# A change to a kernel

A Trainium2 kernel in raw Bass. Each change is traced through the code before it is run; then its result is given, and at the end why.

## The inputs

From the reference program:

~~~python
D_MODEL = 2048
BATCH = 1
SEQ = 256
DEPTH = 1
PLE_DIM = 256
ATTN_HEADS = 16
ATTN_KV_HEADS = 4
ATTN_HEAD_DIM = 64
ATTN_GROUP = ATTN_HEADS // ATTN_KV_HEADS
ATTN_Q_WIDTH = ATTN_HEADS * ATTN_HEAD_DIM
ATTN_KV_WIDTH = ATTN_KV_HEADS * ATTN_HEAD_DIM
WINDOW = 128
ATTN_BLOCK = 128
ROPE_THETA = 10000.0
HGRN_WIDTH = D_MODEL // 2
HGRN_EXPAND = 128
HGRN_HEADS = HGRN_WIDTH // HGRN_EXPAND
HGRN_DK = HGRN_EXPAND
HGRN_DV = HGRN_WIDTH // HGRN_HEADS
HGRN_CHUNK = 64
D_FF = ((8 * D_MODEL + 3 * 256 - 1) // (3 * 256)) * 256
RMS_EPS = 1e-6
IN_SIZES = (ATTN_Q_WIDTH, ATTN_KV_WIDTH, ATTN_KV_WIDTH,
            HGRN_HEADS * HGRN_DK, HGRN_HEADS * HGRN_DK, HGRN_HEADS * HGRN_DV, HGRN_HEADS * HGRN_DV,
            D_MODEL, D_MODEL)
IN_WIDTH = sum(IN_SIZES)
HEAD_DIM = 128
N_HEADS_A = 8
N_HEADS_B = 8
MIX_WIDTH = (N_HEADS_A + N_HEADS_B) * HEAD_DIM
KV_RANK = 256
IDX_HEADS = 16
IDX_DIM = 64
TOPK_MAX = 256
N_BUCKETS = 32
MAX_DISTANCE = 128
D_FF_2 = 5632
EPS = 1e-6
def setup_inputs(seed=0):
    out = dict(first_inputs(seed))
    for name, value in second_inputs(seed + 1).items():
        if name != "x":
            out[name + "_2"] = value
    return out
def setup_inputs(seed=0):
    import zlib
    import numpy as np
    out = dict(_drawn_inputs(seed))
    spreads = {}
    factors = {'hgrn_gnorm': 3.204,
     'g_mix_post': 3.331,
     'g_ffn_pre': 3.302,
     'g_ffn_post': 4.448,
     'g_ple_pre': 8.0,
     'g_ple_post': 4.571,
     'kv_norm_g_2': 8.0,
     'fgate_b_2': 64.0,
     'norm1_g_2': 5.098,
     'norm2_g_2': 8.0,
     'conv_b_2': 7.944,
     'final_g_2': 7.93}
    for name, (base, spread) in spreads.items():
        noise = np.random.default_rng([zlib.crc32(name.encode()), seed]).standard_normal(out[name].shape)
        drawn = base * np.exp(spread * noise) if base else spread * noise
        out[name] = __import__('jax').numpy.asarray(drawn.astype(out[name].dtype))
    for name, factor in factors.items():
        out[name] = (out[name] * factor).astype(out[name].dtype)
    return out
~~~

## The kernel

This version passes the check below. Parts that the changes do not touch are left out, as marked.

~~~python
from contextlib import ExitStack
import numpy as np
import concourse.bass as bass
from concourse import mybir
F32 = mybir.dt.float32
F32R = mybir.dt.float32r
U8 = mybir.dt.uint8
I32 = mybir.dt.int32
ALU = mybir.AluOpType
ACT = mybir.ActivationFunctionType
AX = mybir.AxisListType
P = 128
T = 256
D = 2048
NC = D // P
DFF = 5632
NF = DFF // P
UT = 8
UW = UT * P
RAW = 4
SPL = 3
LOOK = 2
# ... lines 23 to 29 left out
LEVELS = [64, 32, 16, 8, 4, 2, 1]
# ... lines 31 to 33 left out
    at, out = 0, {}
# ... lines 35 to 60 left out
def block2_columns():
# ... lines 62 to 69 left out
    m[64:80] = range(BIW, BIW + 16)
    m[96:104] = range(FB, FB + 8)
# ... lines 72 to 110 stand in the diff
        for i in range(8):
            mix2 += [("w_in_2", (name, i), c) for c in range(NC)]
            if name == "bq":
                mix2 += [("w_uk_2", i, c) for c in range(2)]
# ... lines 115 to 123 left out
class Queue:
    def __init__(self, sem):
        self.sem, self.items, self.count, self.seen = sem, [], 0, {}
    def waits(self, waits):
        need = {}
        def walk(w):
            if w is None:
                return
            if isinstance(w, list):
                for x in w:
                    walk(x)
                return
            s, v = w
            if v > self.seen.get(id(s), 0):
                self.seen[id(s)] = v
                need[id(s)] = (s, v)
        walk(list(waits))
        return list(need.values())
    def __call__(self, fn, *waits, mark=True):
        need = self.waits(waits)
        if mark:
            self.count += 1
        self.items.append((need, fn, (self.sem, 1) if mark else None))
        return (self.sem, self.count) if mark else None
    def dma(self, fn, sem, *waits):
        self.items.append((self.waits(waits), fn, (sem, 16)))
# ... lines 150 to 158 left out
        self.ap, self.free, self.held = ap, [], False
# ... lines 160 to 162 left out
    def next(self):
        self.n += 1
        return self.slots[(self.n - 1) % len(self.slots)]
# ... lines 166 to 168 left out
        for _ in self.slots:
# ... lines 170 to 175 left out
        s.held, s.free = False, free
class Later:
    r = None
def program(nc, d, out):
    ctx = ExitStack()
    with ctx:
# ... lines 182 to 185 left out
        pe, act, dve, pool, sp = (Queue(sem(n)) for n in ("s_pe", "s_act", "s_dve", "s_pool", "s_sp"))
        raw = sb("raw", [P, RAW, UW])
        hi = sb("hi", [P, SPL, UW], F32R)
        lo = sb("lo", [P, SPL, UW], F32R)
        X = sb("X", [P, NC, T])
        XS = sb("XS", [P, NC, 2 * T], F32R)
        HS = sb("HS", [P, 16, 2 * T], F32R)
        prm = sb("prm", [P, NPRM])
        cst = sb("cst", [P, NCST])
        lvl = sb("lvl", [P, len(LEVELS) + 1, P], U8)
# ... lines 196 to 200 left out
        small = sb("small", [P, 96])
        ARENA = 14848
        arena = sb("arena", [P, ARENA])
        banks = [ctx.enter_context(nc.psum_tensor(f"bank{i}", [P, 512], F32)) for i in range(8)]
        W = Ring([b[:, :] for b in banks[0:3]])
        S = [Slot(b[:, :]) for b in banks[3:8]]
# ... lines 207 to 214 left out
        def col(name, i=0, rows=slice(0, P)):
            a = PCOL[name][0] + i
            return prm[rows, a:a + 1]
        def const(name, a=0, b=None, rows=slice(0, P)):
            lo_, hi_ = CCOL[name]
            return cst[rows, lo_ + a:(hi_ if b is None else lo_ + b)]
        ident = const("ident")
        ones = const("ones", 0, P)
        def load(queue, name, dst, src, *waits):
            s = sem(name)
            queue.dma(lambda e: e.dma_start(dst, src), s, *waits)
            return (s, 16)
        def tt(o, a, b, op):
            return lambda e: e.tensor_tensor(o, a, b, op)
        def stt(o, a, s, b, op0, op1):
            return lambda e: e.scalar_tensor_tensor(out=o, in0=a, scalar=s, in1=b, op0=op0, op1=op1)
        def ts(o, a, s1, s2, op0, op1=None):
            if op1 is None:
                return lambda e: e.tensor_scalar(o, a, s1, None, op0)
            return lambda e: e.tensor_scalar(o, a, s1, s2, op0, op1)
        def cp(o, a):
            return lambda e: e.tensor_copy(o, a)
        def acp(o, a):
            return lambda e: e.copy(o, a)
        def fn_(o, a, f, scale=1.0, bias=None, accum=None):
            def go(e):
                kw = {}
                if bias is not None:
                    kw["bias"] = bias
                if accum is not None:
                    kw["accum_out"] = accum
                return e.activation(o, a, f, scale=scale, **kw)
            return go
        def mm(o, l, r, start, stop):
            return lambda e: e.matmul(o, l, r, start=start, stop=stop, skip_group_check=True)
# ... lines 250 to 252 left out
        unit_src, tile_unit = [], []
        for name, n in phases:
            base = len(unit_src)
            unit_src += [(name, i) for i in range(units_of(n))]
# ... lines 257 to 269 stand in the diff
        def step():
            for g in list(tasks):
                if next(g, "end") == "end":
                    tasks.remove(g)
            for g in list(sides):
                if next(g, "end") == "end":
                    sides.remove(g)
        def settle(cond):
            n = 0
            while not cond():
                step()
                n += 1
                assert n < 500, "nothing moves"
        def finish():
# ... lines 284 to 315 stand in the diff
            s = TMP.take()
            t = act(acp(s.ap, bank.ap[:, T:2 * T]), tok, s.free)
# ... lines 318 to 329 left out
        def evict_u(bank, tok, r=None):
# ... lines 331 to 373 left out
        def rms(squares, n, bank):
# ... lines 375 to 378 left out
            t = pe(mm(p, ones, s.ap, False, True), t)
            squares.slot.free = s.free = [t]
            t = act(fn_(r.ap, p, ACT.Sqrt, scale=1.0 / n, bias=const("eps")), t)
# ... lines 382 to 387 stand in the diff
                    yield
                holder.r = rms(squares, n, bank)
                yield
            return go()
        def table(tok_list, tensor, base=0):
            def rhs(i):
# ... lines 394 to 412 stand in the diff
        hg_area = [region(0, HB), region(HB, HB)]
        a_arg = [region(o_ + 1024 * i, 1024) for i in range(2)]
        a_qk = [region(o_ + 1024 * (2 + i), 1024) for i in range(2)]
        a_st = region(o_ + 4096, 1024)
# ... lines 417 to 420 left out
        a_ka = [region(at0 + 2048 + 256 * i, 256) for i in range(2)]
        a_vt = region(at0 + 2560, 512).rearrange("p (t n) -> p t n", t=2)
        a_cos = region(at0 + 3072, 256)
        a_sin = region(at0 + 3328, 256)
        a_s = [region(at0 + 3584 + 768 * i, 768).rearrange("p (h n) -> p h n", h=2) for i in range(2)]
        a_pt = [region(at0 + 5120 + 768 * i, 768).rearrange("p (h n) -> p h n", h=2) for i in range(2)]
# ... lines 427 to 439 stand in the diff
        c2 = float(np.array([np.float32(TWO_PI - c1).view(np.uint32) & np.uint32(0xFFFFF000)], np.uint32).view(np.float32)[0])
        c3 = float(np.float32(TWO_PI - c1 - c2))
        def turn(dst, shift, t):
# ... lines 443 to 446 left out
            t = dve(stt(rr, nn, -c2, rr, ALU.mult, ALU.add), t)
            t = dve(stt(rr, nn, -c3, rr, ALU.mult, ALU.add), t)
            t = dve(ts(rr, rr, float(TWO_PI * shift), 3.1415925, ALU.add, ALU.min), t)
# ... lines 450 to 461 stand in the diff
        lbt = {}
        def bounds_side():
# ... lines 464 to 467 left out
            tb = dve(tt(e1, lb1, mx, ALU.subtract), t)
            ta = act(fn_(e0, e0, ACT.Exp), ta)
            tb = act(fn_(e1, e1, ACT.Exp), tb)
# ... lines 471 to 474 left out
            lbt["t"] = dve(ts(oml, lbs, -1.0, 1.0, ALU.mult, ALU.add), t)
        sides.append(bounds_side())
# ... lines 477 to 483 stand in the diff
            for _ in range(4):
                yield
            t = pe(mm(S[4].ap[0:8, :], t5c, oh, True, True), t_oh, S[4].free)
# ... lines 487 to 491 left out
        kv = {}
        def ev_rope(key, outs, i):
# ... lines 494 to 527 left out
        def ev_turned(dst, r, free, done):
            def go(bank, tok):
                u, t = yield from evict_u(bank, tok, r)
                yield
                yield from turned(u, t, dst, S[4], free, done)
            return go
        def softmax(s_ap, H, tok, sc_, sink=None):
# ... lines 535 to 545 left out
            for h in range(H):
                for i in range(2):
                    part = s_ap[:, h, P * i:P * i + P * (i + 1)]
# ... lines 549 to 555 left out
            t6 = dve(lambda e: e.reciprocal(sm, sm), t5)
            for i in range(2):
# ... lines 558 to 564 stand in the diff
                for i, c in enumerate((0, P, 2 * P)):
                    t = pe(tr(b.ap[:, i * P:(i + 1) * P], s_ap[:, h, c:c + P], ident), tok, b.free)
            yield
# ... lines 568 to 574 stand in the diff
        att_done = []
        def attention_side(w):
            sa, pa, bks = a_s[w], a_pt[w], S[2 * w:2 * w + 2]
            pt_free, s_free = [], []
            for x in range(w, 8, 2):
                gp, j = x // 4, x % 4
# ... lines 581 to 586 stand in the diff
                        for half in range(2):
                            t = pe(mm(b.ap[:, o:o + kn], a_qa[g][half][rows, q0:q0 + P], a_ka[half][rows, 0:kn],
                                      half == 0, half == 1), kv["q", g], kv["k"], b.free)
# ... lines 590 to 610 left out
        htok, hdone, h_on = {}, {}, {}
        def ev_hf(h):
            f, i = h // 4, h % 4
            def go(bank, tok):
                u, t = yield from evict_u(bank, tok, pre)
# ... lines 616 to 622 stand in the diff
                tb = act(fn_(k, u.ap, ACT.Sigmoid, scale=-1.0), t)
                U.give(u, [tb])
# ... lines 625 to 629 left out
        def ev_hq(h):
            f, i = h // 4, h % 4
            def go(bank, tok):
# ... lines 633 to 637 left out
                ta = act(fn_(s.ap, u.ap, ACT.Sigmoid), t, s.free)
                yield
                while f and att["left"]:
# ... lines 641 to 654 stand in the diff
        stages = [128] + LEVELS + [0]
        def hgrn_side(f):
            A = hh[f]
# ... lines 658 to 662 left out
            prior = [att_done, hdone.get(0)]
# ... lines 664 to 670 left out
            for i, h in enumerate(heads):
# ... lines 672 to 674 left out
                tb = dve(lambda e, w=w: e.tensor_tensor_scan(a_bf[:, w], const("ones"), a_arg[1][:, w], 0.0,
# ... lines 676 to 678 left out
            toks = [htok[h, x] for h in heads for x in ("q", "k", "v")]
            at = [{} for _ in stages]
            qk_free = [prior, prior]
            arg_free = [prior, [tb]]
            def differences(n):
                m = stages[n]
                if m:
# ... lines 686 to 692 stand in the diff
                    g = a_arg[n % 2].rearrange("p (n w) -> p n w", w=2 * m)
                    act(fn_(g[:, :, m:2 * m], g[:, :, m:2 * m], ACT.Exp), at[n]["d"])
                    at[n]["e"] = act(fn_(g[:, :, 0:m], g[:, :, 0:m], ACT.Exp, scale=-1.0), at[n]["d"])
# ... lines 696 to 704 left out
            def sums(n):
                m = stages[n]
                qk = a_qk[n % 2]
                left, right, tk = (qk, qk, at[n]["p"]) if m else (A["k"], A["q"], toks)
                pair = S[0:2] if n % 2 else S[2:4]
                if m == 128:
# ... lines 711 to 716 stand in the diff
                            x = (4 * k + i) * P
                            t = pe(mm(b.ap[:, i * P:(i + 1) * P], left[:, x:x + P], right[:, x:x + P], True, True),
                                   tk, b.free)
                at[n]["s"] = t
                qk_free[n % 2] = [t]
            def places(n):
                m = stages[n]
                pair = S[0:2] if n % 2 else S[2:4]
                t = at[n]["s"]
                if m == 128:
# ... lines 727 to 740 stand in the diff
                for k, fstep in enumerate(steps):
# ... lines 742 to 747 stand in the diff
            sqs = []
            for k in range(2):
                b = S[k]
# ... lines 751 to 760 left out
            for k, (tk, b) in enumerate(sqs):
                oq = A["q"][:, 512 * k:512 * k + 512]
                sqb = a_arg[0][:, 512 * k:512 * k + 512]
# ... lines 764 to 767 left out
            for k, (t5_, sqb, oq) in enumerate(sqs):
                b = S[2 + k]
                sqs[k] = (pe(mm(b.ap, ones, sqb, True, True), t5_, b.free), sqb, oq)
            yield
            for k, (tk, sqb, oq) in enumerate(sqs):
                b = S[2 + k]
                t = act(fn_(sqb, b.ap, ACT.Sqrt, scale=1.0 / P, bias=const("eps")), tk)
                b.free = [t]
# ... lines 776 to 786 stand in the diff
                u, t = yield from evict_u(bank, tok, pre)
                yield
                while not U.has():
# ... lines 790 to 803 left out
        ga_tok = [None] * NC
        def ev_ga(n):
            def go(bank, tok):
                t = yield from evict_to(bank, tok, X[:, n, :], x_free, pre)
# ... lines 808 to 819 stand in the diff
            for i in range(2):
                group(xrhs, NC, ev_rope(("q", g), a_qa[g], i))
        for f in range(2):
            for ev in (ev_hf, ev_hq, ev_hi):
# ... lines 824 to 834 stand in the diff
            def go(bank, tok):
                u, t = yield from evict_u(bank, tok, pre)
                yield
                gbs[n] = (act(fn_(u.ap, u.ap, ACT.Sigmoid), t), u)
            return go
# ... lines 840 to 846 stand in the diff
        mx_tok = [None] * NC
        def ev_wb(n):
            def go(bank, tok):
                u, t = yield from evict_u(bank, tok)
                while n not in gbs:
                    yield
# ... lines 853 to 864 stand in the diff
            while m_tok[n] is None:
                yield
            mx_tok[n] = yield from split_to(XS[:, n, :], X[:, n, :], None, m_tok[n], last_gb)
# ... lines 868 to 872 left out
        ER = region(NC * T + 2 * T, NC * T).rearrange("p (c t) -> p c t", c=NC)
        er_tok = [None] * NC
        arena1 = [att_done, hdone[0], hdone[1], yh_tok[7]]
# ... lines 876 to 889 stand in the diff
            def go(bank, tok):
                t = yield from evict_to(bank, tok, Y[:, n, :], free)
                t2 = squares.add(Y[:, n, :], t)
                yield
                y_tok[n] = dve(ts(Y[:, n, :], Y[:, n, :], col(gname, n), None, ALU.mult), t2)
            return go
        def add_post(squares, gnext, xs_free, x_tok, filler):
            finish_tasks()
# ... lines 898 to 903 stand in the diff
                t = dve(tt(Y[:, c, :], Y[:, c, :], r.ap, ALU.mult), r.tok, y_tok[c])
                t = pool(tt(X[:, c, :], X[:, c, :], Y[:, c, :], ALU.add), t, x_tok)
                h, l = XS[:, c, 0:T], XS[:, c, T:2 * T]
# ... lines 907 to 920 stand in the diff
        def add_low(toks, c, xs_free):
            t, t2, h, l, g = toks[c]
            toks[c] = dve(stt(l, X[:, c, :], g, h.bitcast(F32), ALU.mult, ALU.subtract), t2, xs_free)
# ... lines 924 to 929 stand in the diff
            last = group(table(mx_tok, XS), NC, ev_post(n, "g_mix_post", post, arena1))
            if n == 0:
# ... lines 932 to 940 stand in the diff
            hs_tok = [None] * 16
            last_up = [None]
            def pair(i, free):
                slot = i % 16
                eg, eu = mid(i, slot, free, hs_tok)
# ... lines 946 to 954 stand in the diff
                    made += 1
                def rhs_h(i, a=a):
# ... lines 957 to 963 stand in the diff
            while not U.has():
# ... lines 965 to 994 left out
            def go(bank, tok):
                if pi == 0:
                    y_tok[n] = yield from evict_to(bank, tok, Y[:, n, :], y_tok[n])
                    return
                u, t = yield from evict_u(bank, tok)
                t = dve(tt(Y[:, n, :], Y[:, n, :], u.ap, ALU.add), t, y_tok[n])
                U.give(u, [t])
                if pi == 2:
                    t = post1.add(Y[:, n, :], t)
                    yield
                    t = dve(ts(Y[:, n, :], Y[:, n, :], col("g_ffn_post", n), None, ALU.mult), t)
                y_tok[n] = t
            return go
        last_up, hs_free = ffn(nxt, xs_tok, pre1, mid1, down1, last_wb)
# ... lines 1009 to 1022 stand in the diff
                u, t = yield from evict_u(bank, tok, pre2)
                yield
                t = act(fn_(u.ap, u.ap, ACT.Sigmoid), t)
                yield
                while er_tok[n] is None:
                    yield
                t = dve(tt(Y[:, n, :], u.ap, ER[:, n, :], ALU.mult), t, er_tok[n], free)
                U.give(u, [t])
                t = post2.add(Y[:, n, :], t)
                yield
                y_tok[n] = dve(ts(Y[:, n, :], Y[:, n, :], col("g_ple_post", n), None, ALU.mult), t)
# ... lines 1034 to 1043 stand in the diff
        b_bk = b_iq
        b_bq = region(2048, 2048).rearrange("p (c t) -> p c t", c=8)
# ... lines 1046 to 1065 left out
        ar_free = [xs_tok, y_tok]
# ... lines 1067 to 1108 left out
        def ev_plain(key, o, free, scale=None, r=pre3):
            def go(bank, tok):
                plain[key] = yield from evict_to(bank, tok, o, free, r, scale)
            return go
        def ev_wait(key, o, wait, free, scale=None):
            def go(bank, tok):
                while wait not in mt:
                    yield
                plain[key] = yield from evict_to(bank, tok, o, mt[wait], pre3, scale)
# ... lines 1118 to 1149 left out
            def go(bank, tok):
                u, t = yield from evict_u(bank, tok, pre3)
                yield
                aq_tok[i] = yield from split_to(HS[:, 8 + i, :], u.ap, None, t, last)
                U.give(u, [aq_tok[i]])
# ... lines 1155 to 1258 left out
            def go(bank, tok):
                u, t = yield from evict_u(bank, tok)
                yield
                mix_tok[h] = yield from split_to(HS[:, h, :], u.ap, None, t, tok)
                U.give(u, [mix_tok[h]])
            return go
        def fox_side(w):
# ... lines 1266 to 1269 left out
            for h in range(w, 8, 4):
# ... lines 1271 to 1278 left out
                for i in range(2):
                    part = slice(P * i, P * i + P * (i + 1))
# ... lines 1281 to 1289 left out
                pe(mm(o[:, P:T], v0, pa[:, 0, P:2 * P], True, False), mark=False)
                t2 = pe(mm(o[:, P:T], v1, pa[:, 0, 2 * P:3 * P], False, True))
                pt_free = [t2]
# ... lines 1293 to 1302 stand in the diff
        for i in range(2):
            group(rhs, NC, ev_kv(i))
# ... lines 1305 to 1316 left out
        for i in range(8):
            group(rhs, NC, ev_wait(("bk", i), b_bk[:, i, :], "iq_read", None))
# ... lines 1319 to 1332 left out
            def go(bank, tok):
                y_tok[n] = yield from evict_to(bank, tok, Y2[:, n, :], [mt["dsa", 0], mt["dsa", 1]])
            return go
        xs_tok = [None] * NC
        xs_free = last
        sq2 = Squares()
        def ev_o1(n):
            def go(bank, tok):
                u, t = yield from evict_u(bank, tok)
                t = dve(tt(u.ap, u.ap, Y2[:, n, :], ALU.add), t, y_tok[n])
                t = dve(tt(X[:, n, :], X[:, n, :], u.ap, ALU.add), t)
                U.give(u, [t])
                yield
                sq2.add(X[:, n, :], t)
                xs_tok[n] = yield from split_to(XS[:, n, :], X[:, n, :], col("norm2", n), t, xs_free)
# ... lines 1348 to 1382 left out
            def go(bank, tok):
                u, t = yield from evict_u(bank, tok)
                x_tok[n] = t = dve(tt(X[:, n, :], X[:, n, :], u.ap, ALU.add), t, x_tok[n])
                U.give(u, [t])
                if pi == 2:
                    yield
                    sq3.add(X[:, n, :], t)
# ... lines 1390 to 1434 left out
    freq = np.float32(10000.0) ** (-half / np.float32(32))
    put("freq", np.tile(freq.astype(np.float32), 4)[:, None])
# ... lines 1437 to 1458 left out
    for i, (name, key, c) in enumerate(tiles):
        u, pos = i // UT, i % UT
# ... lines 1461 to 1463 left out
        elif name in ("w_uv_2",):
            w[u, :, pos, :] = m[key][c * P:(c + 1) * P, :]
        elif name in cols:
# ... lines 1467 to 1491 left out
    for name, src in (("g_mix_pre", "g_mix_pre"), ("g_mix_post", "g_mix_post"), ("g_ffn_pre", "g_ffn_pre"),
                      ("g_ffn_post", "g_ffn_post"), ("g_ple_pre", "g_ple_pre"), ("g_ple_post", "g_ple_post"),
                      ("norm1", "norm1_g_2"), ("norm2", "norm2_g_2"), ("kvg", "kv_norm_g_2"),
                      ("gnorm", "hgrn_gnorm"), ("cb", "conv_b_2")):
# ... lines 1496 to 1503 left out
    arrays.update(prm=prm, cst=constants(), lvl=level_masks(), onehot=bucket_rows(),
                  x=feature_major(a["x"][0]), p=feature_major(a["p"][0, 0]),
                  positions=np.ascontiguousarray(a["positions"]))
# ... lines 1507 to 1515 left out
~~~

## The check

Each version is built for the chip and then run in the instruction-level simulator with its race detector on. The run must end, and the outputs must be finite and agree with the reference within bounds. A version can fail by a data race, a semaphore race, a deadlock, NaN or inf, wrong values, a read of memory that it has not written, or a refusal by the build. The simulator fills memory that was never written with NaN and refuses most reads of bytes that still belong to an earlier tile. The race detector takes semaphore waits and drains, with what follows from them, as order. Queue order serves between TensorE's matmuls and transposes, except in the row-tile case below; on another engine it does not order a compute instruction's write after an earlier compute instruction's read, whatever the distance. It also counts as data races, when nothing orders them, two engines on one PSUM bank and 32-partition quadrant, reads included; two matmuls from different row tiles of one tiling mode into one bank and quadrant; and two Pool instructions in which different Q7 cores both read or both write the same 16 partitions, the cores being counted from each operand's start partition. A wait on an engine's compute instruction covers its earlier compute instructions. Most reads of SBUF or PSUM bytes last written under another tensor's name are refused, padding included.

## Change 1, to the kernel above

~~~diff
--- before.py
+++ after.py
@@ -72,39 +72,47 @@
     out["misc",] = m
     return out
 def tile_lists():
-    mix1 = []
-    keys = [("k", 0), ("k", 1), ("v", 0), ("v", 1)]
+    def abreast(name, keys):
+        return [(name, key, c) for c in range(NC) for key in keys]
+    mix1 = abreast("w_in", [("k", 0), ("k", 1), ("v", 0)])
+    keys = [("v", 1)]
     for g in range(4):
         keys += [("q", g, 0), ("q", g, 1)]
     for half in range(2):
         for name in ("hf", "hq", "hi"):
             keys += [(name, 4 * half + i) for i in range(4)]
-    keys += [("ga", i) for i in range(12)] + [("hg", i) for i in range(8)] + [("ga", i) for i in range(12, 16)]
+    keys += [("ga", i) for i in range(16)]
     for key in keys:
         mix1 += [("w_in", key, c) for c in range(NC)]
     for n in range(NC):
+        mix1 += [("w_attn_branch", n, c) for c in range(8)]
+    for h in range(8):
+        mix1 += [("w_in", ("hg", h), c) for c in range(NC)]
+    for n in range(NC):
         mix1 += [("w_in", ("gb", n), c) for c in range(NC)]
-        mix1 += [("w_attn_branch", n, c) for c in range(8)]
         mix1 += [("w_hgrn_branch", n, c) for c in range(8)]
     for n in range(NC):
         mix1 += [("w_out", n, c) for c in range(NC)]
     def ffn(up, down):
-        out, made = [], 0
+        out, made = abreast(up, [0, NF, 1]) + [(up, NF + 1, c) for c in range(NC)], 2
         for a, b in PARTS:
             while made < min(b + 1, NF):
                 out += [(up, made, c) for c in range(NC)]
                 out += [(up, NF + made, c) for c in range(NC)]
                 made += 1
             for n in range(NC):
-                out += [(down, n, c) for c in range(a, b)]
+                if (b, n) == (NF, 0):
+                    out += [(down, m, c) for c in range(a, b) for m in range(3)]
+                elif b != NF or n > 2:
+                    out += [(down, n, c) for c in range(a, b)]
         return out
     def proj(a, b):
         return [("w_ple_proj", n, c) for n in range(a, b) for c in range(2)]
-    mix1 += proj(0, 7)
-    ple = proj(7, NC)
-    ple += [("w_ple_gate", n, c) for n in range(NC) for c in range(NC)]
-    mix2 = []
-    keys = [("misc",)] + [("iq", i) for i in range(8)] + [("kv", i) for i in range(2)] + [("aq", i) for i in range(8)]
+    mix1 += proj(0, 8)
+    ple = proj(8, NC) + abreast("w_ple_gate", range(3))
+    ple += [("w_ple_gate", n, c) for n in range(3, NC) for c in range(NC)]
+    mix2 = abreast("w_in_2", [("misc",), ("iq", 0), ("iq", 1)])
+    keys = [("iq", i) for i in range(2, 8)] + [("kv", i) for i in range(2)] + [("aq", i) for i in range(8)]
     for key in keys:
         mix2 += [("w_in_2", key, c) for c in range(NC)]
     for name in ("bq", "bk", "bv"):
@@ -257,13 +265,19 @@
             tile_unit += [(base + i // UT, i % UT) for i in range(n)]
         raw_sem = [sem(f"s_raw{i}") for i in range(RAW)]
         lo_tok, pe_unit = {}, {}
-        state = {"split": 0, "tile": 0, "unit": -1}
+        state = {"fetch": 0, "split": 0, "tile": 0, "unit": -1}
         sides, tasks = [], []
+        def fetch_unit(u):
+            name, i = unit_src[u]
+            r = u % RAW
+            src = d[name][i]
+            state["fetch"] += 1
+            sp.dma(lambda e: e.dma_start(raw[:, r, :], src), raw_sem[r], lo_tok[u - RAW] if u >= RAW else None)
         def split_unit(u):
-            name, i = unit_src[u]
             r, s = u % RAW, u % SPL
-            src = d[name][i]
-            sp.dma(lambda e: e.dma_start(raw[:, r, :], src), raw_sem[r], lo_tok[u - RAW] if u >= RAW else None)
+            state["split"] += 1
+            if state["fetch"] == u:
+                fetch_unit(u)
             free = pe_unit[u - SPL] if u >= SPL else None
             t = act(acp(hi[:, s, :], raw[:, r, :]), (raw_sem[r], 16 * (u // RAW + 1)), free)
             lo_tok[u] = dve(tt(lo[:, s, :], raw[:, r, :], hi[:, s, :].bitcast(F32), ALU.subtract), t, free)
@@ -284,32 +298,39 @@
             settle(lambda: not tasks and not sides)
         def finish_tasks():
             settle(lambda: not tasks)
-        def group(rhs, n, evict, bank=None):
-            bank = bank or W.next()
-            settle(lambda: bank.free is not None)
-            tok = None
+        def next_tile():
+            u, pos = tile_unit[state["tile"]]
+            state["tile"] += 1
+            if u != state["unit"]:
+                state["unit"] = u
+                while state["split"] <= min(u + LOOK, len(unit_src) - 1):
+                    split_unit(state["split"])
+                step()
+            ends = state["tile"] == len(tile_unit) or tile_unit[state["tile"]][0] != u
+            part = slice(pos * P, (pos + 1) * P)
+            return hi[:, u % SPL, part], lo[:, u % SPL, part], u, ends
+        def groups(rhs, n, evicts, bks=None):
+            bks = bks or [W.next() for _ in evicts]
+            settle(lambda: all(b.free is not None for b in bks))
+            toks = [None] * len(bks)
             for i in range(n):
-                u, pos = tile_unit[state["tile"]]
-                state["tile"] += 1
-                if u != state["unit"]:
-                    state["unit"] = u
-                    while state["split"] <= min(u + LOOK, len(unit_src) - 1):
-                        split_unit(state["split"])
-                        state["split"] += 1
-                    step()
-                s = u % SPL
-                last_in_unit = state["tile"] == len(tile_unit) or tile_unit[state["tile"]][0] != u
-                ap, toks = rhs(i)
-                wh = hi[:, s, pos * P:(pos + 1) * P]
-                wl = lo[:, s, pos * P:(pos + 1) * P]
-                pe(mm(bank.ap, wh, ap, i == 0, False), lo_tok[u], toks, bank.free if i == 0 else None, mark=False)
-                last = i == n - 1
-                tok = pe(mm(bank.ap[:, T:2 * T], wl, ap[:, 0:T], False, last), mark=last or last_in_unit)
-                if last_in_unit:
-                    pe_unit[u] = tok
-            bank.free = None
-            tasks.append(evict(bank, tok))
-            return tok
+                for k, bank in enumerate(bks):
+                    wh, wl, u, ends = next_tile()
+                    ap, t = rhs(i)
+                    last = i == n - 1
+                    pe(mm(bank.ap, wh, ap, i == 0, False), lo_tok[u], t, bank.free if i == 0 else None, mark=False)
+                    toks[k] = pe(mm(bank.ap[:, T:2 * T], wl, ap[:, 0:T], False, last), mark=last or ends)
+                    if ends:
+                        pe_unit[u] = toks[k]
+            for bank, tok, evict in zip(bks, toks, evicts):
+                bank.free = None
+                tasks.append(evict(bank, tok))
+            return toks[-1]
+        def group(rhs, n, evict):
+            return groups(rhs, n, [evict])
+        def pause(n):
+            for _ in range(n):
+                yield
         def evict_to(bank, tok, o, free=None, r=None, scale=None):
             while not TMP.has():
                 yield
@@ -382,6 +403,8 @@
             bank.free = [t]
             r.tok = dve(lambda e: e.reciprocal(r.ap, r.ap), t)
             return r
+        def roots_next():
+            act(fn_(small[:, 95:96], const("eps"), ACT.Sqrt))
         def rms_later(squares, n, bank, holder):
             def go():
                 while squares.left:
@@ -394,19 +417,33 @@
                 settle(lambda: tok_list[i] is not None)
                 return tensor[:, base + i, :], tok_list[i]
             return rhs
+        def hold(queues, tok):
+            for q in queues:
+                q.items.append((q.waits([tok]), lambda e: e.nop(), None))
         t_prm = load(sp, "s_prm", prm[:, :], d["prm"])
+        t_xs = []
+        for q in range(4):
+            t_xs.append(load(sp, f"s_x{q}", X[:, 4 * q:4 * q + 4, :], d["x"][:, 4 * q:4 * q + 4, :]))
+            if q < 3:
+                fetch_unit(q)
         t_cst = load(sp, "s_cst", cst[:, :], d["cst"])
-        t_xs = [load(sp, f"s_x{q}", X[:, 4 * q:4 * q + 4, :], d["x"][:, 4 * q:4 * q + 4, :]) for q in range(4)]
-        for q in (pe, act, dve, pool):
-            q.items.append((q.waits([t_prm, t_cst]), lambda e: e.nop(), None))
+        hold((pe, act, dve, pool), t_prm)
         pre = Later()
         sq = Squares()
         xs_tok = []
-        x_read = []
+        x_free = []
         for c in range(NC):
             xs_tok.append(now(split_to(XS[:, c, :], X[:, c, :], col("g_mix_pre", c), t_xs[c // 4], None)))
-            x_read.append(sq.add(X[:, c, :], t_xs[c // 4]))
-        x_free = [xs_tok[-1], x_read[-1]]
+            if c % 4 == 2 and c < 12:
+                split_unit(c // 4)
+        hold((act, dve, pool), t_cst)
+        def squares_side():
+            for c in range(NC):
+                t = sq.add(X[:, c, :], t_xs[c // 4])
+                if c % 3 == 2:
+                    yield
+            x_free.extend([xs_tok[-1], t])
+        tasks.append(squares_side())
         xrhs = table(xs_tok, XS)
         HB = 4096
         o_ = 2 * HB
@@ -427,13 +464,11 @@
         a_ang = [region(at0 + 6656 + 256 * i, 256) for i in range(4)]
         a_pos = region(at0 + 7680, 256)
         lvl_f = region(0, 1024)
-        t_lvl = load(pool, "s_lvl", lvl_f, d["lvl"].rearrange("p n t -> p (n t)"))
+        t_lf = load(sp, "s_lvl", lvl_f, d["lvl"].rearrange("p n t -> p (n t)"))
         posi = a_pos.bitcast(I32)
-        t_pos = load(pool, "s_pos", posi, d["positions"].to_broadcast([P, T]))
-        t_lvl = dve(cp(lvl[:, :, :].rearrange("p n t -> p (n t)"), lvl_f), t_lvl)
+        t_pos = load(sp, "s_pos", posi, d["positions"].to_broadcast([P, T]))
+        t_lvl = []
         pf, ang, nn, rr = a_ang
-        t = dve(cp(pf, posi), t_pos)
-        t = dve(ts(ang, pf, const("freq"), None, ALU.mult), t)
         MAGIC = 12582912.0
         TWO_PI = 2.0 * np.pi
         c1 = 6.28125
@@ -450,12 +485,18 @@
             t = dve(ts(rr, rr, -3.1415925, None, ALU.max), t)
             return act(fn_(dst, rr, ACT.Sin), t)
         rot = {}
-        def rotation_side(t):
+        def rotation_side():
+            yield
+            yield
+            t = dve(cp(pf, posi), t_pos)
+            t = dve(ts(ang, pf, const("freq"), None, ALU.mult), t)
             yield
             t = turn(a_sin, 0.0, t)
             yield
             rot["t"] = turn(a_cos, 0.25, t)
-        sides.append(rotation_side(t))
+            yield
+            t_lvl.append(dve(cp(lvl[:, :, :].rearrange("p n t -> p (n t)"), lvl_f), t_lf))
+        sides.append(rotation_side())
         sc = small
         lb0, lb1 = prm[:, PCOL["lb"][0]:PCOL["lb"][0] + 8], prm[:, PCOL["lb"][0] + 8:PCOL["lb"][1]]
         mx, e0, e1, lbs, oml = (sc[:, 8 * i:8 * i + 8] for i in range(5))
@@ -477,7 +518,7 @@
         z = nc.dram_tensor("t5rows", [8, P, 512], F32, kind="Internal").ap()
         oh = a_st01[0:32, :]
         t5s = a_bf[0:8, 0:512]
-        t_oh = load(pool, "s_oh", oh, d["onehot"])
+        t_oh = load(sp, "s_oh", oh, d["onehot"])
         t5c = prm[0:32, PCOL["t5"][0]:PCOL["t5"][1]]
         t5 = {}
         def table_side():
@@ -558,7 +599,7 @@
                 w = P * (i + 1)
                 part = s_ap[:, :, P * i:P * i + w]
                 t7 = dve(tt(part, part, sm[:, i * H:i * H + H].unsqueeze(2).to_broadcast([P, H, w]), ALU.mult), t6)
-            yield
+            yield from pause(2)
             return t7
         def turn_probs(s_ap, pt_ap, bks, tok, free):
             for h, b in enumerate(bks):
@@ -568,7 +609,7 @@
             for h, b in enumerate(bks):
                 t2 = act(acp(pt_ap[:, h, :], b.ap[:, 0:3 * P]), t, free)
                 b.free = [t2]
-            yield
+            yield from pause(2)
             return t, t2
         ya_tok, yh_tok = [None] * 8, [None] * 8
         att = {"left": 2}
@@ -581,6 +622,7 @@
                 rows = slice(32 * j, 32 * j + 32)
                 while not all(k in kv for k in (("q", 2 * gp), ("q", 2 * gp + 1), "k", ("v", 0), ("v", 1))):
                     yield
+                yield from pause(5 if x == 1 else 1)
                 for i, b in enumerate(bks):
                     g = 2 * gp + i
                     for (q0, kn, o) in ((0, P, 0), (P, 2 * P, P)):
@@ -616,7 +658,7 @@
                 yield
                 while f and att["left"]:
                     yield
-                free = att_done if f else [t_lvl]
+                free = att_done if f else t_lvl
                 w = slice(T * i, T * i + T)
                 k = hh[f]["k"][:, w]
                 htok[h, "s"] = act(fn_(hh[f]["b"][:, w], u.ap, ACT.Sigmoid), t, free)
@@ -641,14 +683,14 @@
                     yield
                 q = hh[f]["q"][:, T * i:T * i + T]
                 t = htok[h, "q"] = dve(stt(q, u.ap, float(P ** -0.5), s.ap, ALU.mult, ALU.mult), ta,
-                                       att_done if f else [t_lvl])
+                                       att_done if f else t_lvl)
                 U.give(u, [t])
                 U.give(s, [t])
             return go
         def ev_hi(h):
             f, i = h // 4, h % 4
             v = hh[f]["v"].rearrange("p (t n) -> p t n", t=2)[:, :, i * P:(i + 1) * P]
-            return ev_turned(v, pre, [t_lvl], lambda t: htok.__setitem__((h, "v"), t))
+            return ev_turned(v, pre, t_lvl, lambda t: htok.__setitem__((h, "v"), t))
         st4 = a_st.rearrange("p (n t) -> p n t", t=P)
         st01 = a_st01.rearrange("p (h t) -> p h t", h=4)
         stz = []
@@ -686,7 +728,7 @@
                     src = a_bf if m >= 64 else A["b"]
                     v = lambda a: a.rearrange("p (n w) -> p n w", w=2 * m)
                     mid = v(src)[:, :, m - 1:m].to_broadcast([P, 1024 // (2 * m), 2 * m])
-                    at[n]["d"] = dve(tt(v(a_arg[n % 2]), v(src), mid, ALU.subtract), tb, arg_free[n % 2])
+                    at[n]["d"] = pool(tt(v(a_arg[n % 2]), v(src), mid, ALU.subtract), tb, arg_free[n % 2])
             def decays(n):
                 m = stages[n]
                 if m:
@@ -711,6 +753,12 @@
                     for i in range(4):
                         t = pe(mm(pair[0].ap[:, i * P:(i + 1) * P], left[:, T * i:T * i + P],
                                   right[:, T * i + P:T * i + T], True, True), tk, pair[0].free)
+                elif m:
+                    for i in range(8):
+                        x = i * P
+                        now_ = right[:, x:x + P].rearrange("p (n w) -> p n w", w=2 * m)[:, :, m:2 * m]
+                        t = pe(mm(pair[0].ap[:, 64 * i:64 * i + 64], left[:, x:x + P], now_, True, True),
+                               tk, pair[0].free)
                 else:
                     for k, b in enumerate(pair):
                         for i in range(4):
@@ -727,14 +775,21 @@
                     at[n]["c"] = dve(cp(a_st01, pair[0].ap), t, prior)
                     pair[0].free = [at[n]["c"]]
                     return
-                before = at[n - 1].get("m", [None, None])
-                at[n]["m"] = []
-                mask = lvl[:, LEVELS.index(m) if m else len(LEVELS), :].unsqueeze(1).to_broadcast([P, 4, P])
+                mask = lvl[:, LEVELS.index(m) if m else len(LEVELS), :]
+                before = at[n - 1].get("c")
+                if m:
+                    v = lambda a: a.rearrange("p (n w) -> p n w", w=2 * m)[:, :, m:2 * m]
+                    o = a_st.rearrange("p (i n w) -> p i n w", i=8, w=2 * m)[:, :, :, m:2 * m]
+                    mk = v(mask).unsqueeze(1).to_broadcast([P, 8, 64 // m, m])
+                    src = pair[0].ap.rearrange("p (i n w) -> p i n w", i=8, w=m)
+                    at[n]["c"] = dve(lambda e: e.copy_predicated(o, mk, src), t, stz, t_lvl, prior, before)
+                    pair[0].free = [at[n]["c"]]
+                    return
+                mask = mask.unsqueeze(1).to_broadcast([P, 4, P])
                 for k, b in enumerate(pair):
                     o = st4[:, 4 * k:4 * k + 4, :]
-                    at[n]["c"] = dve(lambda e, o=o, b=b, mask=mask: e.copy_predicated(
-                        o, mask, b.ap.rearrange("p (n t) -> p n t", n=4)), t, stz, t_lvl, prior, before[k])
-                    at[n]["m"].append(at[n]["c"])
+                    at[n]["c"] = dve(lambda e, o=o, b=b: e.copy_predicated(
+                        o, mask, b.ap.rearrange("p (n t) -> p n t", n=4)), t, before)
                     b.free = [at[n]["c"]]
             steps = (places, sums, products, decays, differences)
             for x in range(len(stages) + len(steps) - 1):
@@ -742,6 +797,8 @@
                     n = x - (len(steps) - 1 - k)
                     if 0 <= n < len(stages):
                         fstep(n)
+                    if k == 1:
+                        yield
                 yield
             t4 = at[-1]["c"]
             vt = A["v"].rearrange("p (t n) -> p t n", t=2)
@@ -776,11 +833,12 @@
                 sqs[k] = (t, sqb, oq)
             yield
             for k, (tk, sqb, oq) in enumerate(sqs):
-                t = dve(lambda e, sqb=sqb: e.reciprocal(sqb, sqb), tk)
-                t = dve(stt(oq, oq, col("gnorm"), sqb, ALU.mult, ALU.mult), t)
                 for i2 in range(2):
-                    h_on[4 * f + 2 * k + i2] = (t, oq[:, T * i2:T * i2 + T])
-                yield
+                    sq1, oq1 = sqb[:, T * i2:T * i2 + T], oq[:, T * i2:T * i2 + T]
+                    t = dve(lambda e, sq1=sq1: e.reciprocal(sq1, sq1), tk)
+                    yield
+                    t = dve(stt(oq1, oq1, col("gnorm"), sq1, ALU.mult, ALU.mult), t)
+                    h_on[4 * f + 2 * k + i2] = (t, oq1)
             hdone[f] = [t, hdone["pv"]]
         def ev_hg(h):
             def go(bank, tok):
@@ -808,12 +866,12 @@
                 yield
                 ga_tok[n] = act(fn_(X[:, n, :], X[:, n, :], ACT.Sigmoid), t)
             return go
-        group(xrhs, NC, ev_rope("k", a_ka, 0))
-        group(xrhs, NC, ev_rope("k", a_ka, 1))
+        def ev_v(i):
+            return ev_turned(a_vt[:, :, i * P:(i + 1) * P], pre, None, lambda t: kv.__setitem__(("v", i), t))
+        groups(xrhs, NC, [ev_rope("k", a_ka, 0), ev_rope("k", a_ka, 1), ev_v(0)])
+        hold((pe,), t_cst)
         tasks.append(rms_later(sq, D, S[4], pre))
-        for i in range(2):
-            group(xrhs, NC, ev_turned(a_vt[:, :, i * P:(i + 1) * P], pre, None,
-                                      lambda t, i=i: kv.__setitem__(("v", i), t)))
+        group(xrhs, NC, ev_v(1))
         for w in range(2):
             sides.append(attention_side(w))
         for g in range(4):
@@ -824,11 +882,7 @@
                 for i in range(4):
                     group(xrhs, NC, ev(4 * f + i))
             sides.append(hgrn_side(f))
-        for n in range(12):
-            group(xrhs, NC, ev_ga(n))
-        for h in range(8):
-            group(xrhs, NC, ev_hg(h))
-        for n in range(12, 16):
+        for n in range(NC):
             group(xrhs, NC, ev_ga(n))
         gbs = {}
         def ev_gb(n):
@@ -840,7 +894,7 @@
         def ev_wa(n):
             def go(bank, tok):
                 u, t = yield from evict_u(bank, tok)
-                t = dve(tt(X[:, n, :], X[:, n, :], u.ap, ALU.mult), t, ga_tok[n])
+                ga_tok[n] = t = dve(tt(X[:, n, :], X[:, n, :], u.ap, ALU.mult), t, ga_tok[n])
                 U.give(u, [t])
             return go
         m_tok = [None] * NC
@@ -853,12 +907,15 @@
                 tg, g = gbs[n]
                 t = dve(tt(u.ap, u.ap, g.ap, ALU.mult), t, tg)
                 U.give(g, [t])
-                m_tok[n] = dve(tt(X[:, n, :], X[:, n, :], u.ap, ALU.add), t)
+                m_tok[n] = dve(tt(X[:, n, :], X[:, n, :], u.ap, ALU.add), t, ga_tok[n])
                 U.give(u, [m_tok[n]])
             return go
+        for n in range(NC):
+            group(table(ya_tok, HS), 8, ev_wa(n))
+        for h in range(8):
+            group(xrhs, NC, ev_hg(h))
         for n in range(NC):
             last_gb = group(xrhs, NC, ev_gb(n))
-            group(table(ya_tok, HS), 8, ev_wa(n))
             last_wb = group(table(yh_tok, HS, 8), 8, ev_wb(n))
         assert not sides
         def merged_split(n):
@@ -876,14 +933,24 @@
         t_p = load(pool, "s_p", pbuf, d["p"], arena1)
         def p_split(slot, free):
             return [now(split_to(HS[:, slot + i, :], pbuf[:, i, :], None, t_p, free)) for i in range(2)]
-        def ev_er(n):
-            def go(bank, tok):
-                yield
-                yield
-                yield
-                yield
-                er_tok[n] = yield from evict_to(bank, tok, ER[:, n, :], arena1)
-            return go
+        def proj(n, slot, bank):
+            for k in range(2):
+                o = bank.ap[:, T * k:T * k + T]
+                for c in range(2):
+                    wh, wl, u, ends = next_tile()
+                    h, l = HS[:, slot + c, 0:T], HS[:, slot + c, T:2 * T]
+                    pe(mm(o, wh, h, c == 0, False), lo_tok[u], p_tok, bank.free, mark=False)
+                    pe(mm(o, wh, l, False, False), mark=False)
+                    t = pe(mm(o, wl, h, False, c == 1))
+                    if ends:
+                        pe_unit[u] = t
+            def evict():
+                yield from pause(3)
+                er_tok[n] = er_tok[n + 1] = act(
+                    acp(ER[:, n:n + 2, :].rearrange("p c t -> p (c t)"), bank.ap), t, arena1)
+                bank.free = [er_tok[n]]
+            bank.free = None
+            tasks.append(evict())
         Y = region(0, NC * T).rearrange("p (c t) -> p c t", c=NC)
         y_tok = [None] * NC
         def ev_post(n, gname, squares, free):
@@ -898,6 +965,8 @@
             filler(0)
             r = rms(squares, D, S[4])
             filler(1)
+            filler(2)
+            filler(3)
             nxt = Squares()
             toks = []
             for c in range(NC):
@@ -907,14 +976,15 @@
                 g = col(gnext, c)
                 t2 = act(fn_(h, X[:, c, :], ACT.Identity, scale=g), t, xs_free)
                 toks.append((t, t2, h, l, g))
-                if c:
-                    add_low(toks, c - 1, xs_free)
+                if c > 1:
+                    add_low(toks, c - 2, xs_free)
+            add_low(toks, NC - 2, xs_free)
             add_low(toks, NC - 1, xs_free)
             y_tok[:] = [toks[-1]] * NC
             def squares_later():
                 for c in range(NC):
                     nxt.add(X[:, c, :], toks[c])
-                    if c % 4 == 3:
+                    if c % 3 == 2:
                         yield
             tasks.append(squares_later())
             return nxt, toks
@@ -924,6 +994,7 @@
         def no_filler(i):
             pass
         post = Squares()
+        roots_next()
         p_tok = []
         t_x = None
         for n in range(NC):
@@ -932,9 +1003,7 @@
                 t_x = load(pool, "s_xagain", X[:, :, :], d["x"], mx_tok)
                 p_tok = p_split(14, last_wb)
         def filler1(i):
-            for n in (range(0, 4), range(4, 7))[i]:
-                bank = S[n] if n < 4 else None
-                group(table(p_tok, HS, 14), 2, ev_er(n), bank=bank)
+            proj(2 * i, 14, S[i])
         nxt, xs_tok = add_post(post, "g_ffn_pre", last, t_x, filler1)
         def ffn(nxt, xs_tok, pre, mid, down, hs_free):
             rhs = table(xs_tok, XS)
@@ -946,9 +1015,11 @@
                 hs_tok[slot] = None
                 group(rhs, NC, eg)
                 last_up[0] = group(rhs, NC, eu)
-                if i == 0:
-                    tasks.append(rms_later(nxt, D, S[4], pre))
-            made = 0
+            (g0, u0), (g1, u1) = (mid(i, i, hs_free, hs_tok) for i in range(2))
+            groups(rhs, NC, [g0, u0, g1])
+            group(rhs, NC, u1)
+            tasks.append(rms_later(nxt, D, S[4], pre))
+            made = 2
             for pi, (a, b) in enumerate(PARTS):
                 while made < min(b + 1, NF):
                     pair(made, hs_free)
@@ -957,7 +1028,13 @@
                     slot = (a + i) % 16
                     settle(lambda: hs_tok[slot] is not None)
                     return HS[:, slot, :], hs_tok[slot]
-                for n in range(NC):
+                n = 0
+                if b == NF:
+                    settle(lambda: None not in hs_tok)
+                    roots_next()
+                    groups(rhs_h, b - a, [down(n, pi) for n in range(3)])
+                    n = 3
+                for n in range(n, NC):
                     hs_free = group(rhs_h, b - a, down(n, pi))
             return last_up[0], hs_free
         def gated(u, t, keep):
@@ -1009,14 +1086,10 @@
         def filler2(i):
             if i == 0:
                 p_tok[:] = p_split2
-            for n in (range(7, 11), range(11, 14))[i]:
-                bank = S[n - 7] if n < 11 else None
-                group(table(p_tok, HS, 12), 2, ev_er(n), bank=bank)
+            proj(8 + 2 * i, 12, S[i])
         p_split2 = p_split(12, hs_free)
         pre2 = Later()
         nxt, xs_tok = add_post(post1, "g_ple_pre", last_up, None, filler2)
-        for n in range(14, NC):
-            group(table(p_tok, HS, 12), 2, ev_er(n))
         post2 = Squares()
         def ev_ple(n, free):
             def go(bank, tok):
@@ -1034,10 +1107,10 @@
             return go
         rhs = table(xs_tok, XS)
         y_before = list(y_tok)
-        for n in range(NC):
+        groups(rhs, NC, [ev_ple(n, y_before) for n in range(3)])
+        tasks.append(rms_later(nxt, D, S[4], pre2))
+        for n in range(3, NC):
             last = group(rhs, NC, ev_ple(n, y_before))
-            if n == 1:
-                tasks.append(rms_later(nxt, D, S[4], pre2))
         pre3 = Later()
         nxt, xs_tok = add_post(post2, "norm1", last, None, no_filler)
         b_iq = region(0, 2048).rearrange("p (c t) -> p c t", c=8)
@@ -1293,10 +1366,9 @@
                 yield
                 mix_tok[8 + h] = yield from split_bank(HS[:, 8 + h, :], o, b, t2, mt["uv"])
             mt["fox", w] = [mix_tok[8 + h], t2]
-        group(rhs, NC, ev_misc)
-        group(rhs, NC, ev_plain(("iq", 0), b_iq[:, 0, :], ar_free))
+        groups(rhs, NC, [ev_misc] + [ev_plain(("iq", i), b_iq[:, i, :], ar_free) for i in range(2)])
         tasks.append(rms_later(nxt, D, S[4], pre3))
-        for i in range(1, 8):
+        for i in range(2, 8):
             group(rhs, NC, ev_plain(("iq", i), b_iq[:, i, :], ar_free))
             if i == 2:
                 sides.append(index_side())
~~~

### Trace

1. The hunks, in order.
 - `tile_lists`: weight order; `abreast` interleaves three keys; `hg` moves after `w_attn_branch`.
 - `fetch_unit`/`split_unit`: DMA into `raw` is separated from the splitting.
 - `group` becomes `next_tile` + `groups` over one or three W banks.
 - `roots_next`: ScalarE writes `small[:, 95:96]`.
 - Prologue: loads reordered, `hold`, squares as a task, lvl/positions/onehot on SP, `t_lvl` now a list.
 - Attention: extra pauses.
 - HGRN: `differences` on Pool; level sums use 64 columns per head block in one bank; four-dimensional `copy_predicated`; tail in halves.
 - `ev_wa`/`ev_wb`: token passing through `ga_tok`.
 - `proj`: three matmuls per c into S[0..3], replacing `ev_er`.
 - `add_post`: four fillers, `add_low` lagging by two.
 - `ffn`, ple and block 2: three groups at a time.

2. Does the tile order match the consumers? The first `groups` takes k0, k1, v0 for each c, and `abreast("w_in", ...)` emits c outer, key inner: equal. The FFN list is (0, NF, 1) abreast, then NF+1, then made=2; the kernel does `[g0, u0, g1]`, `u1`, `made = 2`. In the last part the list emits c outer with m in 0..2 once, then n = 3..15; the kernel does the same. `proj(0, 8)` is 16 tiles, and four calls of 2 x 2 tiles read 16; `proj(8, NC)` likewise. Block 2: misc, iq0, iq1, then iq 2..7. All agree.

3. Unit pipeline. `fetch_unit(0..2)` leaves fetch=3. `split_unit(0)`, `(1)`, `(2)` run at c=2, 6, 10, leaving split=3. Entering unit 0 splits nothing. Unit 1 splits 3: fetch==3, so it is fetched into raw slot 3 with no wait; hi/lo slot 0 waits on `pe_unit[0]`, set when `ends` was true. Unit 2 splits 4: raw slot 0 waits on `lo_tok[0]`, and its semaphore target is 32. A middle unit 40 splits 42 with `pe_unit[39]` present. At the end `min` caps the split. In `groups`, `mark=last or ends` makes the stored token real. `proj` always marks. Closed.

4. Constants before use. ScalarE, VectorE and Pool hold for `t_cst` after the XS splits, which read `col` from prm only. PE holds only after the first `groups`. During it `table_side` issues `mm(S[4]..., t5c, oh)`: prm and its own `t_oh`. `ev_v(0)` is only queued before the PE hold, so its transposes with `ident` follow it.

5. Can `t_lvl` or `x_free` be read while empty? The first `groups` is 48 tiles, or six units and six steps. `rotation_side` yields twice, sets `rot["t"]` in step 5 and appends to `t_lvl` in step 6. `ev_hf` comes many groups later and evaluates the list at issue. `squares_side` yields at c=2, 5, 8, 11, 14 and extends `x_free` in step 6, long before `ev_ga`. The SP loads write fp32 or bitcast int32 regions, with no cast evident.

6. HGRN level sums. For m=64, `now_` is [P, 1, 64]; for m=8, [P, 8, 8]; for m=1, [P, 64, 1]: always 64 columns. Eight outputs at 64*i fill 512 fp32, one bank. Each is start and stop, so a later clear of the bits harms no open sum. The destination is (i=8, n=64/m, w=2m) sliced m:2m, shape [P, 8, 64/m, m]; mask and source have the same shape, three free dimensions. Rows holding the query factor are masked as before, and the dropped first-half columns have no valid query at that level. The mask is U8, the source PSUM, one PSUM input on VectorE.

7. Ordering there. `before = at[n-1].get("c")`: n=1 takes the copy of stage 0, n=8 takes stage 7. Stage 8 drops `stz` and `prior`, which stage 1 on the same queue awaited. Odd stages use S[0], even ones S[2], and stage 8 also S[3]; each waits for its own bank's `free`. The added yield falls after `sums(n)`, while `places(n)` already ran a trip later, so no new holder of a bank appears.

8. Pool `differences`: operands are `a_bf`, `A["b"]`, `a_arg`, all SBUF fp32, all 128 partitions, so each Q7 core stays on its own partitions. It waits `tb` and `arg_free[n % 2]`. The exponentials wait `at[n]["d"]`, now a Pool token. Later overwriters through `at[-1]["c"]` inherit the Pool reads by the chain d, e, product, sum, copy. The product's assignment of `arg_free` is left out.

9. HGRN tail: each half's reciprocal waits the ScalarE token, the stt waits the reciprocal, and `hdone` keeps the last. `ev_wa` writes X and stores the token; `ev_wb` awaits it. ga(0) is fifteen groups earlier than wa(0), and ga(15) fifteen wa groups before wa(15), so tokens exist.

10. `proj`: k=0 starts at c=0, accumulates hi·h, hi·l, lo·h twice, and stops. k=1's start clears the bank's bits after k=0 has finished; the Trainium skill (PSUM page) says data survive. Evict copies 512 fp32 to two adjacent ER rows. `bank.free=None` is cleared by the task; `finish_tasks` in the next `add_post` guarantees it before `proj(8, ...)`. HS 14,15 are overwritten only after mids whose PE token follows these matmuls.

11. `roots_next` writes column 95, which nothing printed reads. Successive calls are separated by cross-engine round trips through ScalarE. Other uses of `small` in left-out lines are not visible. `add_low`: c=2 gives 0, c=15 gives 13, then 14 and 15: complete.

12. g0, u0, g1 hold all three W banks, and `group(rhs, NC, u1)` settles on g0's bank before `rms_later` is appended. If eviction waited for `pre` before releasing the bank, "nothing moves" would fire. The visible part of `evict_to` takes TMP and copies the upper half at once, without asking for r; the release is left out. In the other three places `rms_later` comes straight after the three groups. The question stays open on unseen lines; the printed start of the eviction leans towards an early release.

13. `hg` later: its tasks take U slots first-in, and `gbs[n]` is held only for one wb. `h_on` comes from sides that do not need the held banks. The last FFN part settles on `None not in hs_tok`, satisfiable since all 44 rows were queued.

14. Weighing: no printed line shows a race or a mismatch. The riskiest new access is the fourth FFN group's claim on a W bank before `rms_later`; next is the Pool write to `a_arg`, closed by `arg_free` and `at[n]["d"]`. A pass is forecast, with a build-time stall as the main alternative.

Verdict before the run: it passes the check (chance of passing: 72 in 100).

### Result

The version passed the check.

## Why change 1 passed

A near version failed with a data race:

~~~text
RaceCondition: Single-core race (core 0)
WRITE(arena) without proper synchronization with prior op WRITE(arena) which is DVE instruction #403, but this WRITE is only synchronized with DVE instructions through #402.
Prior Instruction I-23764 : DVE Reciprocal wait:S[s_act]>=316 out=[dt.float32@arena_set+8704:[[14848, 128], [1, 512]]] in=[dt.float32@arena_set+8704:[[14848, 128], [1, 512]]]  update:S[s_dve]++1
Current Instruction I-18621 : ACT Activation out=[dt.float32@arena_set+8704:[[14848, 128], [1, 512]]] in=[dt.float32@bank6_set:[[512, 128], [1, 512]], dt.float32@cst_set+1408:[[1410, 128], [1, 1]], 0.0078125, 0] func=ActivationFunctionType.Sqrt  update:S[s_act]++1
~~~

From that version to this one:

~~~diff
--- before.py
+++ after.py
@@ -441,5 +441,5 @@
             for c in range(NC):
                 t = sq.add(X[:, c, :], t_xs[c // 4])
-                if c % 4 == 3:
+                if c % 3 == 2:
                     yield
             x_free.extend([xs_tok[-1], t])
@@ -831,9 +831,13 @@
                 t = act(fn_(sqb, b.ap, ACT.Sqrt, scale=1.0 / P, bias=const("eps")), tk)
                 b.free = [t]
-                t = dve(lambda e: e.reciprocal(sqb, sqb), t)
-                t = dve(stt(oq, oq, col("gnorm"), sqb, ALU.mult, ALU.mult), t)
+                sqs[k] = (t, sqb, oq)
+            yield
+            for k, (tk, sqb, oq) in enumerate(sqs):
                 for i2 in range(2):
-                    h_on[4 * f + 2 * k + i2] = (t, oq[:, T * i2:T * i2 + T])
-                yield
+                    sq1, oq1 = sqb[:, T * i2:T * i2 + T], oq[:, T * i2:T * i2 + T]
+                    t = dve(lambda e, sq1=sq1: e.reciprocal(sq1, sq1), tk)
+                    yield
+                    t = dve(stt(oq1, oq1, col("gnorm"), sq1, ALU.mult, ALU.mult), t)
+                    h_on[4 * f + 2 * k + i2] = (t, oq1)
             hdone[f] = [t, hdone["pv"]]
         def ev_hg(h):
@@ -981,5 +985,5 @@
                 for c in range(NC):
                     nxt.add(X[:, c, :], toks[c])
-                    if c % 4 == 3:
+                    if c % 3 == 2:
                         yield
             tasks.append(squares_later())
~~~

The riskiest spot is the HGRN tail. Queued functions run only at emission, so a lambda sees a loop variable's final value unless it is bound as a default. The code decides this.

The near version queues `dve(lambda e: e.reciprocal(sqb, sqb), t)` with `sqb` unbound. By emission it names the k=1 half, while the wait `t` still belongs to the k=0 `Sqrt`.

The message fits. `a_arg[0]` starts at `o_`, 2 * 4096 = 8192, so 8704 is 512 further, the k=1 half. `bank6` is `S[3]`, the k=1 bank. A DVE Reciprocal writes 8704, and the ACT Sqrt of k=1 writes it with nothing ordering the two. The prior instruction is very likely the k=0 reciprocal, misdirected; the message does not name its k. That version would likely also leave the k=0 root uninverted; in the order that the message gives, the k=1 `Sqrt` then overwrites what the misdirected reciprocal wrote (the values were not reported).

The passing version writes `lambda e, sq1=sq1: e.reciprocal(sq1, sq1)`, so each half keeps its own slice and its own `tk`. `stt(...)` and `fn_(...)` receive their operands when called and need no default. The kernel before the change had `lambda e, sqb=sqb`, the same protection.

The near version also differs in its loop split and yields, but the address in the message is explained by the binding alone.

The trace in hindsight. The forecast was right. No step tested the deciding point: step 9 checked the waits of the tail ("each half's reciprocal waits the ScalarE token") and never asked which slice the deferred lambda names.
Step 9 is also false in "ga(0) is fifteen groups earlier than wa(0)": sixteen `ga` groups are issued first, so it is sixteen earlier.
Step 12 left the W bank release on unseen lines; the completed build settles that no stall occurs. Step 8's product and `arg_free` link, step 11's other uses of `small` and step 13's U order also rested on left-out lines. The pass shows that the simulator found no fault there, and settles nothing about the chip.

To carry over. When a change rewrites a loop that queues lambdas for later emission, check that every loop variable the lambda uses is bound as a default argument, because its wait token is fixed at queueing while its operands otherwise are not.
